# A change to a kernel

A Trainium2 kernel in raw Bass. Each change is traced through the code before it is run; then its result is given, and at the end why.

## The inputs

From the reference program:

~~~python
D_MODEL = 2048
BATCH = 1
SEQ = 256
DEPTH = 1
GLA_HEADS = 4
GLA_KW = D_MODEL // 2
GLA_VW = D_MODEL
GLA_DK = GLA_KW // GLA_HEADS
GLA_DV = GLA_VW // GLA_HEADS
GATE_RANK = 16
GATE_NORM = 16.0
CHUNK = 64
CONV_W = D_MODEL
CONV_K = 3
FFN_HIDDEN = 4 * D_MODEL
EPS = 1e-6
_WIDTHS = (GLA_KW, GLA_KW, GLA_VW, GLA_VW, GATE_RANK, CONV_W, CONV_W, CONV_W, D_MODEL, D_MODEL)
IN_COLS = GLA_KW * 2 + GLA_VW * 2 + GATE_RANK + CONV_W * 3 + D_MODEL * 2
HEAD_DIM = 64
MIX_WIDTH = D_MODEL
N_HEADS_A = (MIX_WIDTH // 2) // HEAD_DIM
N_HEADS_B = (MIX_WIDTH // 2) // HEAD_DIM
WIDTH_A = N_HEADS_A * HEAD_DIM
WIDTH_B = N_HEADS_B * HEAD_DIM
IN_WIDTH = 4 * WIDTH_A + 4 * WIDTH_B
DILATED_CONFIGS = ((128, 1), (512, 4), (2048, 16))
NUM_BUCKETS = 32
T5_MAX_DISTANCE = 1024
GRID_W = 64
NA_ROWS = 8
NA_COLS = 16
NA_COL_BLOCKS = GRID_W // NA_COLS
NA_KEY_COLS = 2 * NA_COLS
DEEPNORM_ALPHA = (2.0 * DEPTH) ** 0.25
DEEPNORM_BETA = (8.0 * DEPTH) ** -0.25
LN_EPS = 1e-5
def setup_inputs(seed=0):
    out = dict(first_inputs(seed))
    for name, value in second_inputs(seed + 1).items():
        if name != "x":
            out[name + "_2"] = value
    return out
def setup_inputs(seed=0):
    import zlib
    import numpy as np
    out = dict(_drawn_inputs(seed))
    spreads = {}
    factors = {'b_gate': 8.0,
     'g_gla_norm': 8.0,
     'g_ffn': 3.442,
     'g_final': 2.777,
     't5_bias_2': 8.0,
     'na_rpb_2': 5.137,
     'ln_bias_2': 2.84}
    for name, (base, spread) in spreads.items():
        noise = np.random.default_rng([zlib.crc32(name.encode()), seed]).standard_normal(out[name].shape)
        drawn = base * np.exp(spread * noise) if base else spread * noise
        out[name] = jnp.asarray(drawn.astype(out[name].dtype))
    for name, factor in factors.items():
        out[name] = (out[name] * factor).astype(out[name].dtype)
    return out
~~~

## The kernel

This version passes the check below. Parts that the changes do not touch are left out, as marked.

~~~python
import numpy as np
import concourse.bass as bass
from concourse import mybir
from contextlib import ExitStack
D = 2048
EPS = 1e-6
LN_EPS = 1e-5
ALPHA = 2.0 ** 0.25
G_MIX, B_GATE, G_GLA, CONV, G_FFN, G_FIN = 0, 16, 24, 28, 76, 92
UNITS = ([("q", j) for j in range(2)] + [("k", j) for j in range(2)] + [("v", j) for j in range(4)]
         + [("ga", j) for j in range(4)] + [("r", j) for j in range(4)] + [("ya", j) for j in range(4)]
         + [(n, j) for j in range(4) for n in ("cc", "cx", "cb")]
         + [("gb", j) for j in range(4)] + [("yb", j) for j in range(4)] + [("wo", j) for j in range(4)]
         + [(n, 4 * q + j) for q in range(4) for n in ("up", "down") for j in range(4)]
         + [(n, g) for g in range(4) for n in ("q2", "k2", "v2")]
         + [("y", g) for g in range(4)] + [("out", j) for j in range(4)])
UI = {key: u for u, key in enumerate(UNITS)}
NS = 4 * len(UNITS)
LATER = {"q": ("turn_qk",), "k": ("turn_qk",), "r": ("turn_r",), "cx": ("turn_cx", "conv0", "conv1"), "cb": ("mul_cb",),
         "yb": ("turn_yb",), "wo": ("turn_wo",), "up": ("turn_up",), "q2": ("none", "turn_qk2"),
         "k2": ("turn_qk2",), "y": ("none", "turn_y")}
LEVELS = (128, 64, 32, 16, 8, 4, 2, 1)
def spans(m):
    if m == 0:
        return [(2, 0, 128)]
    return [(0, 0, 0), (1, 128, 128)]
# ... lines 27 to 96 left out
    if job in ("t5", "lr", "lr_turn", "lr_back"):
# ... lines 98 to 112 left out
def tmp_use(job, a):
    if job == "post" and UNITS[a][0] in ("q", "k", "r", "cc", "cb", "yb", "up", "q2", "k2", "y"):
        return [a]
    if job in ("turn_wo", "turn_x2"):
        return [a]
    return []
SN = {}
TN = {}
def number():
    order = [("vg",)] + [("x", g, b) for g in range(4) for b in range(2)] + [("vr",)]
    tmps = []
    for s in range(NS):
        for job, a in jobs(s):
            order += side_uses(job, a)
            tmps += tmp_use(job, a)
    for n, key in enumerate(order):
        SN[key] = n
    for n, u in enumerate(tmps):
        TN[u] = n
    return tmps
TMPS = number()
def two_block_program(nc, T, C, out):
# ... lines 135 to 137 left out
    ALU = mybir.AluOpType
    ACT = mybir.ActivationFunctionType
    AX = mybir.AxisListType
    ctx = ExitStack()
    with ctx:
        KB = 1024
# ... lines 144 to 150 left out
        def at(name, reg, off, shape, dt=f32):
            return nc.alloc_sbuf_tensor_at(name, shape, dt, offset=region[reg] + off)
        def small(name, shape, dt=f32, bytes_=4):
            n = bytes_
            for s in shape[1:]:
                n *= s
            t = nc.alloc_sbuf_tensor_at(name, shape, dt, offset=misc[0])
            misc[0] += (n + 31) // 32 * 32
            return t
        raw = [at(f"raw{i}", "raw", 8 * KB * i, [128, 4, 512]) for i in range(3)]
        whi = [at(f"whi{i}", "hi", 8 * KB * i, [128, 4, 512], f32r) for i in range(3)]
        wlo = [at(f"wlo{i}", "lo", 8 * KB * i, [128, 4, 512], f32r) for i in range(3)]
        A_hi, A_lo = (at("setA_" + n, "A", o, [128, 16, 256], f32r) for n, o in (("hi", 0), ("lo", 16 * KB)))
        B_hi, B_lo = (at("setB_" + n, "B", o, [128, 16, 256], f32r) for n, o in (("hi", 0), ("lo", 16 * KB)))
        tmp = [at(f"tmp{i}", "tmp", 4 * KB * i, [128, 2, 512]) for i in range(3)]
        X0 = at("X0", "X", 0, [128, 2, D])
        QK = at("QK", "X", 0, [128, 8, 256])
        SC = at("SC", "X", 8 * KB, [128, 3, 4, 128])
        X1 = at("X1", "X", 0, [128, 2, D])
        bia = [at(f"bia{i}", "X", 2 * KB * i, [128, 2, 256]) for i in range(2)]
        Sm = [at(f"Sm{i}", "X", 4 * KB + 2 * KB * i, [128, 2, 256]) for i in range(2)]
        PT = [at(f"PT{i}", "X", 8 * KB + 2 * KB * i, [128, 2, 256], f32r) for i in range(2)]
# ... lines 173 to 177 left out
        RB = at("RB", "X", 4 * KB, [16, 7, 128])
        t5t = at("t5t", "X", 8 * KB, [32, 16])
        VR = at("VR", "Y", 12 * KB + 64, [92, 128])
        VG = at("VG", "Y", 12 * KB + 576, [16, 128])
        GA = at("GA", "Y", 0, [128, 2, D])
        YT = at("YT", "Y", 0, [128, 16, 256])
        V = at("V", "V", 0, [128, 2, D])
        zp = at("zp", "V", 0, [128, 4, 258])
        uu = at("uu", "V", 5 * KB, [128, 4, 256])
        GB = at("GB", "V", 0, [128, 2, D])
# ... lines 188 to 194 left out
        DD = at("DD", "B", 24 * KB, [128, 8, 256])
# ... lines 196 to 212 left out
        VT = small("VT", [128, 108])
# ... lines 214 to 220 left out
        den = [small(f"den{i}", [128, 2]) for i in range(2)]
        rd = [small(f"rd{i}", [128, 2]) for i in range(2)]
# ... lines 223 to 228 left out
        acc = [[ctx.enter_context(nc.psum_tensor(f"acc{i}{t}", [128, 512], f32)) for t in range(2)] for i in range(2)]
        side = [ctx.enter_context(nc.psum_tensor(f"side{i}", [128, 512], f32)) for i in range(4)]
        t5_d = nc.dram_tensor("t5_scratch", [16, 128, 512], f32).ap()
        rb_d = nc.dram_tensor("rb_scratch", [16, 7, 64, 128], f32).ap()
        xs_d = nc.dram_tensor("x_scratch", [256, D], f32).ap()
        def sem(name):
            return ctx.enter_context(nc.semaphore(name))
        s_first = [sem(f"s_first{i}") for i in range(2)]
        s_raw = [sem(f"s_raw{i}") for i in range(3)]
        s_xin = [sem(f"s_xin{i}") for i in range(4)]
        s_id, s_vg, s_vr, s_c = sem("s_id"), sem("s_vg"), sem("s_vr"), sem("s_c")
        s_tab, s_rb, s_rbd, s_t5 = sem("s_tab"), sem("s_rb"), sem("s_rbd"), sem("s_t5")
        s_x1, s_gf, s_xs, s_mk, s_ln = sem("s_x1"), sem("s_gf"), sem("s_xs"), sem("s_mk"), sem("s_ln")
# ... lines 242 to 244 left out
        s_hi, s_lo = sem("s_hi"), sem("s_lo")
        s_mm = sem("s_mm")
        s_ev = [sem(f"s_ev{i}") for i in range(2)]
        s_full = [sem(f"s_full{i}") for i in range(4)]
        s_read = [sem(f"s_read{i}") for i in range(4)]
        s_th = sem("s_th")
        s_lvl, s_one, s_z, s_scz, s_z0 = (sem(n) for n in ("s_lvl", "s_one", "s_z", "s_scz", "s_z0"))
        s_sq = [sem(f"s_sq{i}") for i in range(3)]
        s_ms, s_rt, s_rstd = sem("s_ms"), sem("s_rt"), sem("s_rstd")
        s_wh, s_wl, s_as, s_g1, s_cum = sem("s_wh"), sem("s_wl"), sem("s_as"), sem("s_g1"), sem("s_cum")
# ... lines 255 to 258 left out
        s_mb, s_nm, s_ex = sem("s_mb"), sem("s_nm"), sem("s_ex")
        s_pn, s_ph, s_pl = sem("s_pn"), sem("s_ph"), sem("s_pl")
# ... lines 261 to 263 left out
        s_dv, s_ac, s_po = sem("s_dv"), sem("s_ac"), sem("s_po")
        def full(*key):
            n = SN[key]
            return s_full[n % 4], n // 4 + 1
        def seen(*key):
            n = SN[key]
            return s_read[n % 4], n // 4 + 1
        def mm_done(u):
            return s_mm, 4 * u + 4
        def evacuated(u):
            return s_ev[u % 2], 2 * (u // 2) + 2
        def split_done(s):
            return 4 + s
        def arrived(s):
            return s_raw[s % 3], 16 * (s // 3 + (s % 3 > 0))
        def bias_in(h):
            return s_bia[h % 2], sum(32 if i < 16 else 64 for i in range(h % 2, h + 1, 2))
        def tmp_of(u):
            return tmp[TN[u] % 3]
        def tmp_free(u):
            n = TN[u] - 3
            if n < 0:
                return s_lvl, 1
            kind, j = UNITS[TMPS[n]]
            if kind == "wo":
                return s_sq[1], 2 * j + 2
            if kind == "down":
                return s_sq[2], 2 * (j - 12) + 2
            if kind == "cc":
                return full("turn", TMPS[n] + 1, 1)
            return full("turn", TMPS[n], 1)
        def hi_lo_of(u):
            kind, j = UNITS[u]
            if kind in ("ya", "yb", "up", "q2", "k2", "v2", "y"):
                return B_hi, B_lo
            return A_hi, A_lo
        def ready(u, kk):
            kind, j = UNITS[u]
            part = kk // 2
            if u == 0:
                return seen("x", kk // 4, part % 2)
            if kind == "ya" and j == 0:
                return seen("turn", UI["r", kk // 4], part % 2)
            if kind == "yb" and j == 0:
                return s_cv, part + 1
            if kind == "wo" and j == 0:
                return seen("turn", UI["yb", kk // 4], part % 2)
            if kind == "up" and j == 0:
                return seen("turn", UI["wo", kk // 4], part % 2)
            if kind == "down" and j % 4 == 0:
                return seen("turn", UI["up", j + kk // 4], part % 2)
            if kind == "q2" and j == 0:
                return seen("turn", UI["down", 12 + kk // 4], part % 2)
            if kind == "out" and j == 0:
                return s_yl, part + 1
            return None
# ... lines 320 to 333 left out
        def weights(s):
            kind, j = UNITS[s // 4]
            r0 = 512 * (s % 4)
            c0 = 512 * j
            if kind in ("q", "k", "v", "r", "ga", "gb", "cb", "cc", "cx"):
                w = w_in
                c0 += {"q": 0, "k": 1024, "v": 2048, "r": 4096, "cb": 6160, "cc": 8208, "cx": 10256, "ga": 12304,
                       "gb": 14352}[kind]
            elif kind in ("q2", "k2", "v2", "y"):
                w = w2
                c0 = 512 * (j % 2) + {"q2": 0, "k2": 1024, "v2": 2048, "y": 3072}[kind] + (0 if j < 2 else 4096)
            elif kind == "up":
                w = T["w_ffn_up"][0]
            elif kind == "down":
                w = T["w_ffn_down"][0]
                c0 = 512 * (j % 4)
                r0 += 2048 * (j // 4)
            else:
                w = T[{"ya": "w_gla_out", "yb": "w_conv_out", "wo": "w_o", "out": "w_out_2"}[kind]][0]
            return w[r0:r0 + 512, c0:c0 + 512].rearrange("(k p) n -> p k n", p=128)
        x_v = T["x"].rearrange("a (t p) d -> (a p) t d", p=128)
        o_v = out.rearrange("a (t p) d -> (a p) t d", p=128)
        xs_v = xs_d.rearrange("(t p) d -> p t d", p=128)
        def asf(ap):
            return ap.bitcast(f32)
        def two(ap):
            return ap.rearrange("p (a b) -> p a b", a=2)
        def sync(e):
            def load_x(g):
                e.dma_start(X0[:, :, 512 * g:512 * g + 512], x_v[:, :, 512 * g:512 * g + 512]).then_inc(s_xin[g], 16)
            load_x(0)
            for i in range(2):
                e.dma_start(raw[0][:, 2 * i:2 * i + 2, :], weights(0)[:, 2 * i:2 * i + 2, :]).then_inc(s_first[i], 16)
            load_x(1)
            e.dma_start(raw[1][:, :, :], weights(1)).then_inc(s_raw[1], 16)
            load_x(2)
            e.dma_start(raw[2][:, :, :], weights(2)).then_inc(s_raw[2], 16)
            load_x(3)
            for s in range(NS):
                if s + 3 < NS:
                    e.wait_ge(s_lo, split_done(s))
                    e.dma_start(raw[s % 3][:, :, :], weights(s + 3)).then_inc(s_raw[s % 3], 16)
                if s == 4 * UI["yb", 3] + 3:
                    e.wait_ge(*full("mix", 3, 1))
                    e.wait_ge(s_t5, 128)
                    e.wait_ge(s_rbd, 112)
                    e.dma_start(X1[:, :, :], x_v).then_inc(s_x1, 16)
            for t in range(2):
                for j in (0, 1, 3, 2):
                    if j == 3:
                        e.wait_ge(s_op, t + 1)
                    else:
                        e.wait_ge(s_od, 3 * t + (0, 1, 2).index(j) + 1)
                    e.dma_start(o_v[:, t, 512 * j:512 * j + 512], X2[:, t, 512 * j:512 * j + 512]).then_inc(s_out, 16)
            e.wait_ge(s_out, 128)
            e.wait_ge(s_xs, 32)
            e.wait_ge(s_t5, 128)
            e.wait_ge(s_rbd, 112)
        def pool(e):
            po = 0
            e.dma_start(VG[:, :], T["g_mix"].rearrange("o (r c) -> (o r) c", c=128)).then_inc(s_vg, 16)
            e.wait_ge(s_xin[2], 16)
            row = 0
            for name in ("b_gate", "g_gla_norm", "conv_w", "g_ffn", "g_final"):
# ... lines 398 to 406 left out
                row += n
            e.dma_start(tmp[2][:, :, :], C["lvl"].rearrange("p (a m) t -> p a (m t)", a=2)).then_inc(s_c, 16)
            e.dma_start(wlr[:, :, :], w_in[:, 6144:6160].rearrange("(k p) n -> p k n", p=128)).then_inc(s_c, 16)
            e.dma_start(wgu[:, :], T["w_gate_up"][0]).then_inc(s_c, 16)
            e.wait_ge(s_c, 48)
            e.tensor_copy(lvl[:, :, :], tmp[2][:, :, :].rearrange("p a (m t) -> p (a m) t", t=128)).then_inc(s_lvl, 1)
            e.memset(ones[:, :], 1.0).then_inc(s_one, 1)
            def fetch_bias(h):
# ... lines 415 to 508 left out
        def scalar(e):
# ... lines 510 to 512 left out
            n = SN["vg",]
            e.activation(VT[:, 0:16], side[n % 4][:, 0:16], ACT.Copy).then_inc(s_read[n % 4], 1)
            e.wait_ge(*seen("vg"))
            def split(s):
                r = s % 3
                if s == 0:
                    for k in range(4):
                        e.wait_ge(s_first[k // 2], 16)
                        e.activation(whi[0][:, k, :], raw[0][:, k, :], ACT.Copy).then_inc(s_hi, 1)
                    return
                e.wait_ge(*arrived(s))
                if s >= 3:
                    e.wait_ge(s_mm, s - 2)
                e.activation(whi[r][:, :, :], raw[r][:, :, :], ACT.Copy).then_inc(s_hi, 1)
            def hi_of(key, dst, b):
                n = SN[key]
                e.wait_ge(*full(*key))
                e.activation(dst[:, 2 * b:2 * b + 2, :], two(side[n % 4][:, :]), ACT.Copy).then_inc(s_th, 1)
            def hi_scaled(key, dst, col, b):
                n = SN[key]
                e.wait_ge(*full(*key))
                for j in range(2):
                    g = VT[:, col + 2 * b + j:col + 2 * b + j + 1]
                    h = e.activation(dst[:, 2 * b + j, :], side[n % 4][:, 256 * j:256 * j + 256], ACT.Copy, scale=g)
                h.then_inc(s_th, 1)
            def turn_x(g):
                for b in range(2):
                    hi_scaled(("x", g, b), A_hi[:, 4 * g:4 * g + 4, :], G_MIX + 4 * g, b)
            def copies(u, dst, scale):
                for b in range(2):
                    n = SN["turn", u, b]
                    e.wait_ge(*full("turn", u, b))
                    e.activation(dst[:, 2 * b:2 * b + 2, :], two(side[n % 4][:, :]), ACT.Copy,
                                 scale=scale).then_inc(s_read[n % 4], 1)
            def squares(u, i, j):
                tm = tmp_of(u)
                e.wait_ge(*evacuated(u))
                e.wait_ge(*tmp_free(u))
                for t in range(2):
                    e.activation(tm[:, t, :], X1[:, t, 512 * j:512 * j + 512], ACT.Square,
                                 accum_out=ssq[i][:, t, j:j + 1]).then_inc(s_sq[i], 1)
            def root(n):
                e.wait_ge(s_ms, n + 1)
                e.activation(sst[n][:, :], sst[n][:, :], ACT.Sqrt).then_inc(s_rt, 1)
            def post(u):
# ... lines 558 to 562 left out
                if kind in ("q", "k", "cc", "cb", "q2", "k2"):
                    rs = rstd[2] if kind in ("q2", "k2") else rstd[0]
                    e.wait_ge(s_rstd, 3 if kind in ("q2", "k2") else 1)
                    e.wait_ge(*tmp_free(u))
                    e.activation(tmp_of(u)[:, 0, :], a0[:, :], ACT.Copy, scale=rs[:, 0:1]).then_inc(ev, 1)
                elif kind == "v":
                    e.wait_ge(s_rstd, 1)
                    e.activation(V[:, 0, 512 * j:512 * j + 512], a0[:, :], ACT.Copy, scale=rstd[0][:, 0:1]).then_inc(ev, 1)
                elif kind in ("ga", "gb"):
                    if kind == "gb":
# ... lines 573 to 594 left out
                                     scale=rstd[2][:, t:t + 1]).then_inc(s_vh, 1)
                elif kind == "out" and j == 2:
                    e.activation(lrs[:, :], sst[2][:, :], ACT.Sqrt).then_inc(s_ac, 1)
            turn_x(0)
            split(0)
            for s in range(NS):
                if s == 0:
                    turn_x(1)
                    split(1)
                    turn_x(2)
                if s + 2 < NS:
                    split(s + 2)
                if s == 1:
                    turn_x(3)
                    n = SN["vr",]
                    e.wait_ge(*full("vr"))
                    e.activation(VT[:, 16:108], side[n % 4][:, 0:92], ACT.Copy).then_inc(s_read[n % 4], 1)
                    e.wait_ge(*seen("vr"))
                for job, a in jobs(s):
                    if job == "square":
                        for g in range(4):
                            e.wait_ge(s_xin[g], 16)
                        for h in range(2):
                            if a == 1:
# ... lines 619 to 623 left out
                    elif job == "t5":
                        n = SN["t5",]
                        e.wait_ge(*full("t5"))
                        e.activation(t5v[:, :], side[n % 4][0:16, :], ACT.Copy).then_inc(s_read[n % 4], 1)
                    elif job == "lr_split":
                        e.wait_ge(s_c, 48)
                        e.activation(wlr_hi[:, :, :], wlr[:, :, :], ACT.Copy).then_inc(s_wh, 1)
                    elif job in ("lr", "lr_back"):
                        n = SN[job,]
                        e.wait_ge(*full(job))
                        e.activation(lrT[:, :], side[n % 4][0:16, 0:256], ACT.Copy).then_inc(s_read[n % 4], 1)
                    elif job == "lr_turn":
                        n = SN[job,]
# ... lines 637 to 725 left out
                    elif job == "att":
                        if a % 2 and a >= 3:
# ... lines 728 to 730 left out
                            e.activation(YT[0:64, p, :], side[n % 4][0:64, 0:256], ACT.Copy)
                            e.activation(YT[64:128, p, :], side[n % 4][0:64, 256:512], ACT.Copy).then_inc(s_read[n % 4], 1)
                        for h in ((a - 2, a - 1) if a >= 2 and a % 2 == 0 else ()):
                            n = SN["probs", h]
                            e.wait_ge(*full("probs", h))
                            if h >= 2:
                                e.wait_ge(*full("values", h // 2 - 1))
                            e.activation(PT[h % 2][:, :, :], two(side[n % 4][:, :]), ACT.Copy).then_inc(s_ph, 1)
                        for h in ((a, a + 1) if a < 32 and a % 2 == 0 else ()):
                            b = h % 2
                            e.wait_ge(s_nm, h + 1)
                            for t in range(2):
                                e.activation(Sm[b][:, t, :], Sm[b][:, t, :], ACT.Exp, bias=nmx[b][:, t:t + 1],
                                             accum_out=den[b][:, t:t + 1]).then_inc(s_ex, 1)
                    elif job == "post":
                        post(a)
# ... lines 747 to 753 left out
        def vector(e):
            dv = 0
            th = 0
            e.wait_ge(*seen("vg"))
            def split(s):
                r = s % 3
                if s == 0:
                    for k in range(4):
                        e.wait_ge(s_hi, k + 1)
                        e.tensor_tensor(wlo[0][:, k, :], raw[0][:, k, :], asf(whi[0][:, k, :]),
                                        ALU.subtract).then_inc(s_lo, 1)
                    return
                e.wait_ge(s_hi, split_done(s))
                e.tensor_tensor(wlo[r][:, :, :], raw[r][:, :, :], asf(whi[r][:, :, :]), ALU.subtract).then_inc(s_lo, 1)
            def lo_of(key, lo, hi, b):
                nonlocal th
                n = SN[key]
                th += 1
                e.wait_ge(s_th, th)
                e.tensor_tensor(lo[:, 2 * b:2 * b + 2, :], two(side[n % 4][:, :]), asf(hi[:, 2 * b:2 * b + 2, :]),
                                ALU.subtract).then_inc(s_read[n % 4], 1)
            def lo_scaled(key, lo, hi, col, b):
                nonlocal th
                n = SN[key]
                th += 1
                e.wait_ge(s_th, th)
                for j in range(2):
                    g = VT[:, col + 2 * b + j:col + 2 * b + j + 1]
                    d = e.scalar_tensor_tensor(out=lo[:, 2 * b + j, :], in0=side[n % 4][:, 256 * j:256 * j + 256], scalar=g,
                                               in1=asf(hi[:, 2 * b + j, :]), op0=ALU.mult, op1=ALU.subtract)
                d.then_inc(s_read[n % 4], 1)
            def turn_x(g):
                for b in range(2):
                    lo_scaled(("x", g, b), A_lo[:, 4 * g:4 * g + 4, :], A_hi[:, 4 * g:4 * g + 4, :], G_MIX + 4 * g, b)
            def rms(n):
                nonlocal dv
                count = (2, 4, 4)[n]
                e.wait_ge(s_sq[n], 2 * count)
                e.tensor_reduce(sst[n][:, :], ssq[n][:, :, 0:count], AX.X, ALU.add).then_inc(s_dv, 1)
                dv += 1
                e.wait_ge(s_dv, dv)
                e.tensor_scalar(sst[n][:, :], sst[n][:, :], 1.0 / D, EPS, ALU.mult, ALU.add).then_inc(s_ms, 1)
                e.wait_ge(s_rt, n + 1)
                e.reciprocal(rstd[n][:, :], sst[n][:, :]).then_inc(s_rstd, 1)
            def land(m):
                for i, (o, ss, t0) in enumerate(spans(m)):
                    n = SN["gram", m, i]
                    ps = side[n % 4][:, :].rearrange("p (h t) -> p h t", h=4)
                    e.wait_ge(*full("gram", m, i))
                    e.wait_ge(s_scz, 1)
                    if m == 0:
                        e.tensor_copy(SC[:, o, :, :], ps).then_inc(s_read[n % 4], 1)
                    else:
                        mk = lvl[:, 7 if m < 0 else m - 1, :].unsqueeze(1).to_broadcast([128, 4, 128])
                        e.wait_ge(s_lvl, 1)
                        e.copy_predicated(SC[:, o, :, :], mk, ps).then_inc(s_read[n % 4], 1)
# ... lines 810 to 824 left out
            def post(u):
# ... lines 826 to 865 left out
                elif kind in ("wo", "down"):
                    if kind == "wo":
                        e.wait_ge(s_x1, 16)
                    for t in range(2):
                        xv = X1[:, t, 512 * (j % 4):512 * (j % 4) + 512]
                        e.tensor_tensor(xv, acc[u % 2][t][:, :], xv, ALU.add).then_inc(ev, 1)
                elif kind == "up":
                    e.wait_ge(s_rstd, 2)
                    e.wait_ge(*tmp_free(u))
                    e.tensor_scalar(tmp_of(u)[:, 1, :], a1[:, :], rstd[1][:, 1:2], 0.0, ALU.mult, ALU.max).then_inc(ev, 1)
                elif kind == "v2":
                    if j == 3:
                        e.wait_ge(*full("scores", 23))
                    for t in range(2):
                        e.wait_ge(s_vh, 2 * j + t + 1)
                        e.scalar_tensor_tensor(out=vlo[j][:, t, :], in0=acc[u % 2][t][:, :], scalar=rstd[2][:, t:t + 1],
                                               in1=asf(vhi[j][:, t, :]), op0=ALU.mult, op1=ALU.subtract).then_inc(ev, 1)
                elif kind == "out":
                    e.wait_ge(s_x2[j], 16)
                    for t in range(2):
# ... lines 886 to 890 left out
                        e.wait_ge(ev, 2 * (u // 2) + t + 1)
                        e.bn_stats(bst[:, t, j, :], xv).then_inc(s_dv, 1)
                        dv += 1
                        if j == 3:
                            e.wait_ge(s_dv, dv)
                            e.bn_aggr(mv[:, t, :], bst[:, t, :, :].rearrange("p a b -> p (a b)")).then_inc(s_dv, 1)
                            dv += 1
                            finish(t)
            def finish(t):
                v, r, m = lvar[:, t:t + 1], lrs[:, t:t + 1], nmu[:, t:t + 1]
                e.wait_ge(s_dv, dv)
                e.tensor_scalar(v, mv[:, t, 1:2], LN_EPS, None, ALU.add).then_inc(s_var, 1)
                e.wait_ge(s_sd, t + 1)
                e.reciprocal(r, v).then_inc(s_rs, 1)
                e.wait_ge(s_rs, t + 1)
                e.scalar_tensor_tensor(out=m, in0=mv[:, t, 0:1], scalar=-1.0, in1=r, op0=ALU.mult,
                                       op1=ALU.mult).then_inc(s_nmu, 1)
                e.wait_ge(s_ln, 32)
                for j in range(3):
                    xv = X2[:, t, 512 * j:512 * j + 512]
                    gn, bi = lngB[:, 512 * j:512 * j + 512], lnbB[:, 512 * j:512 * j + 512]
                    last_stage(xv, gn, bi, t, r)
            def last_stage(xv, gn, bi, t, r):
                nonlocal dv
                e.scalar_tensor_tensor(out=xv, in0=xv, scalar=mv[:, t, 0:1], in1=gn, op0=ALU.subtract,
                                       op1=ALU.mult).then_inc(s_dv, 1)
                dv += 1
                e.wait_ge(s_dv, dv)
                e.scalar_tensor_tensor(out=xv, in0=xv, scalar=r, in1=bi, op0=ALU.mult, op1=ALU.add).then_inc(s_od, 1)
            turn_x(0)
            split(0)
            for s in range(NS):
                if s == 0:
                    turn_x(1)
                    split(1)
                    turn_x(2)
                if s + 2 < NS:
                    split(s + 2)
                if s == 1:
                    turn_x(3)
                    e.wait_ge(*seen("vr"))
                for job, a in jobs(s):
                    if job == "rms":
                        rms(a)
                    elif job == "lr_split":
                        e.wait_ge(s_wh, 1)
                        e.tensor_tensor(wlr_lo[:, :, :], wlr[:, :, :], asf(wlr_hi[:, :, :]), ALU.subtract).then_inc(s_wl, 1)
                    elif job == "gate":
                        for b in range(4):
# ... lines 940 to 946 left out
                    elif job == "logsig":
                        e.wait_ge(s_as, 1)
                        e.scalar_tensor_tensor(out=QK[:, :, :], in0=DD[:, :, :], scalar=0.0, in1=QK[:, :, :], op0=ALU.min,
                                               op1=ALU.subtract).then_inc(s_g1, 1)
                    elif job == "scan":
                        e.wait_ge(s_g1, 1)
# ... lines 953 to 1035 left out
                    elif job == "att":
                        for h in ((a - 2, a - 1) if a >= 2 and a % 2 == 0 else ()):
# ... lines 1038 to 1041 left out
                            e.wait_ge(s_ph, h + 1)
                            e.tensor_tensor(PTl[h // 8][b][:, :, :], two(side[n % 4][:, :]), asf(PT[b][:, :, :]),
                                            ALU.subtract).then_inc(s_read[n % 4], 1)
                        for h in ((a - 1, a) if a < 32 and a % 2 else ()):
                            b = h % 2
                            e.wait_ge(s_ex, 2 * h + 2)
                            e.reciprocal(rd[b][:, :], den[b][:, :]).then_inc(s_dv, 1)
                            dv += 1
                            e.wait_ge(s_dv, dv)
                            for t in range(2):
                                d = e.tensor_scalar(Sm[b][:, t, :], Sm[b][:, t, :], rd[b][:, t:t + 1], None, ALU.mult)
                            d.then_inc(s_pn, 1)
                        for h in ((a, a + 1) if a < 32 and a % 2 == 0 else ()):
                            b = h % 2
                            n = SN["scores", h]
# ... lines 1057 to 1065 left out
                            e.wait_ge(*seen("scores", h))
                            e.tensor_reduce(mx[b][:, :], Sm[b][:, :, :], AX.X, ALU.max).then_inc(s_dv, 1)
                            dv += 1
                            e.wait_ge(s_dv, dv)
                            e.tensor_scalar(nmx[b][:, :], mx[b][:, :], -1.0, None, ALU.mult).then_inc(s_nm, 1)
                    elif job == "post":
                        post(a)
        def tensor(e):
            def take(key):
                n = SN[key]
                if n >= 4:
                    e.wait_ge(s_read[n % 4], n // 4)
                return side[n % 4], s_full[n % 4]
            def vectors(key, src, n):
                bank, done = take(key)
                e.transpose(bank[:, 0:n], src[:, :], ident[0:n, 0:n]).then_inc(done, 1)
            def products(s, tiles=(0, 1), ks=range(4)):
                u, c, r = s // 4, s % 4, s % 3
                hi, lo = hi_lo_of(u)
                if c == 0 and ks[0] == 0 and u >= 2:
                    e.wait_ge(*evacuated(u - 2))
                for k in ks:
                    kk = 4 * c + k
                    if kk % 2 == 0 and ready(u, kk):
                        e.wait_ge(*ready(u, kk))
                    if s == 0:
                        e.wait_ge(s_lo, k + 1)
                    elif k == ks[0]:
                        e.wait_ge(s_lo, split_done(s))
                    for t in tiles:
                        o = acc[u % 2][t][:, :]
                        xh, xl = hi[:, kk, 128 * t:128 * t + 128], lo[:, kk, 128 * t:128 * t + 128]
                        e.matmul(o, xl, whi[r][:, k, :], start=kk == 0, stop=False)
                        e.matmul(o, xh, wlo[r][:, k, :], start=False, stop=False)
                        f = e.matmul(o, xh, whi[r][:, k, :], start=False, stop=kk == 15)
                if k == 3 and (s < NS - 3 or s == NS - 1):
                    f.then_inc(s_mm, 1)
            def turn(key, b, src):
                bank, done = take(key)
                for j in range(2):
                    for t in range(2):
                        f = e.transpose(bank[:, 256 * j + 128 * t:256 * j + 128 * t + 128], src(t, 2 * b + j), ident[:, :])
                f.then_inc(done, 1)
            def turn_x(g):
                e.wait_ge(s_xin[g], 16)
                for b in range(2):
                    turn(("x", g, b), b, lambda t, j: X0[:, t, 512 * g + 128 * j:512 * g + 128 * j + 128])
            def gram(m):
                if m < 0:
                    for n in range(2):
                        for j in range(2):
                            for b in range(2):
                                e.wait_ge(*seen("turn", UI["qk"[n], j], b))
                    lh, rh = kT, qT
                else:
                    e.wait_ge(s_kq, 2 * m + 2)
                    lh = rh = QK
                for i, (o, ss, t0) in enumerate(spans(m)):
                    bank, done = take(("gram", m, i))
                    for h in range(4):
                        for dd in range(2):
                            j = 2 * h + dd
                            f = e.matmul(bank[:, 128 * h:128 * h + 128], lh[:, j, ss:ss + 128], rh[:, j, t0:t0 + 128],
                                         start=dd == 0, stop=dd == 1)
                    f.then_inc(done, 1)
            def mix(h):
                vh = slice(512 * h, 512 * h + 512)
                if h == 0:
                    for i in range(2):
                        e.wait_ge(*seen("gram", 7, i))
                    for j in range(4):
                        e.wait_ge(*evacuated(UI["v", j]))
                bank, done = take(("mix", h, 0))
                e.matmul(bank[:, :], SC[:, 0, h, :], V[:, 0, vh], start=True, stop=True).then_inc(done, 1)
                bank, done = take(("mix", h, 1))
                e.matmul(bank[:, :], SC[:, 2, h, :], V[:, 0, vh], start=True, stop=False)
                e.matmul(bank[:, :], SC[:, 1, h, :], V[:, 1, vh], start=False, stop=True).then_inc(done, 1)
# ... lines 1143 to 1161 left out
            def probs(h):
                b = h % 2
                e.wait_ge(s_pn, h + 1)
                bank, done = take(("probs", h))
                for s in range(2):
                    for t in range(2):
                        f = e.transpose(bank[:, 256 * s + 128 * t:256 * s + 128 * t + 128],
                                        Sm[b][:, t, 128 * s:128 * s + 128], ident[:, :])
                f.then_inc(done, 1)
# ... lines 1171 to 1181 left out
                                         x[:, s, 128 * j + 64 * i:128 * j + 64 * i + 64],
                                         y[i][:, s, :], start=s == 0 and n == 0, stop=s == 1 and n == 2)
                f.then_inc(done, 1)
            e.wait_ge(s_id, 16)
            e.wait_ge(s_vg, 16)
            vectors(("vg",), VG, 16)
            turn_x(0)
            for s in range(NS):
                if s == 0:
                    products(0, ks=(0,))
                    turn_x(1)
                    products(0, ks=(1, 2))
                    turn_x(2)
                    products(0, ks=(3,))
                elif s == 1:
                    products(1, ks=(0,))
                    turn_x(3)
                    products(1, ks=(1, 2, 3))
                    e.wait_ge(s_vr, 80)
                    vectors(("vr",), VR, 92)
                elif s < NS - 3:
# ... lines 1203 to 1207 left out
                for job, a in jobs(s):
                    if job == "t5":
                        bank, done = take(("t5",))
                        e.wait_ge(s_tab, 32)
                        e.matmul(bank[0:16, :], t5t[:, :], oneh[:, :], start=True, stop=True).then_inc(done, 1)
                    elif job == "lr":
                        e.wait_ge(s_wl, 1)
# ... lines 1215 to 1303 left out
_INS = ["x", "g_mix", "w_in", "w_gate_up", "b_gate", "g_gla_norm", "w_gla_out", "conv_w", "w_conv_out", "w_o", "g_ffn",
        "w_ffn_up", "w_ffn_down", "g_final", "w_in_2", "w_out_2", "t5_bias_2", "na_rpb_2", "ln_gain_2", "ln_bias_2"]
def kernel(**inputs):
# ... lines 1307 to 1311 left out
    arrays, T, C = {}, {}, {}
    for name in _INS:
        a = _np.ascontiguousarray(inputs[name])
        arrays[f"in_{name}"] = a
        T[name] = nc.dram_tensor(f"in_{name}", a.shape, _mybir.dt.from_np(a.dtype), kind="ExternalInput").ap()
    for name, a in shape_constants().items():
        arrays[f"const_{name}"] = a
        C[name] = nc.dram_tensor(f"const_{name}", a.shape, _mybir.dt.from_np(a.dtype), kind="ExternalInput").ap()
    out = nc.dram_tensor("out", (1, 256, 2048), _mybir.dt.float32, kind="ExternalOutput").ap()
# ... lines 1321 to 1324 left out
~~~

## The check

Each version is built for the chip and then run in the instruction-level simulator with its race detector on. The run must end, and the outputs must be finite and agree with the reference within bounds. A version can fail by a data race, a semaphore race, a deadlock, NaN or inf, wrong values, a read of memory that it has not written, or a refusal by the build. The simulator fills memory that was never written with NaN and refuses most reads of bytes that still belong to an earlier tile. The race detector takes semaphore waits and drains, with what follows from them, as order. Queue order serves between TensorE's matmuls and transposes, except in the row-tile case below; on another engine it does not order a compute instruction's write after an earlier compute instruction's read, whatever the distance. It also counts as data races, when nothing orders them, two engines on one PSUM bank and 32-partition quadrant, reads included; two matmuls from different row tiles of one tiling mode into one bank and quadrant; and two Pool instructions in which different Q7 cores both read or both write the same 16 partitions, the cores being counted from each operand's start partition. A wait on an engine's compute instruction covers its earlier compute instructions. Most reads of SBUF or PSUM bytes last written under another tensor's name are refused, padding included.

## Change 1, to the kernel above

~~~diff
--- before.py
+++ after.py
@@ -233,9 +233,9 @@
         xs_d = nc.dram_tensor("x_scratch", [256, D], f32).ap()
         def sem(name):
             return ctx.enter_context(nc.semaphore(name))
-        s_first = [sem(f"s_first{i}") for i in range(2)]
+        s_first = [[sem(f"s_first{s}{i}") for i in range(2)] for s in range(2)]
         s_raw = [sem(f"s_raw{i}") for i in range(3)]
-        s_xin = [sem(f"s_xin{i}") for i in range(4)]
+        s_xa, s_xin = sem("s_xa"), [sem(f"s_xin{i}") for i in range(4)]
         s_id, s_vg, s_vr, s_c = sem("s_id"), sem("s_vg"), sem("s_vr"), sem("s_c")
         s_tab, s_rb, s_rbd, s_t5 = sem("s_tab"), sem("s_rb"), sem("s_rbd"), sem("s_t5")
         s_x1, s_gf, s_xs, s_mk, s_ln = sem("s_x1"), sem("s_gf"), sem("s_xs"), sem("s_mk"), sem("s_ln")
@@ -248,6 +248,7 @@
         s_full = [sem(f"s_full{i}") for i in range(4)]
         s_read = [sem(f"s_read{i}") for i in range(4)]
         s_th = sem("s_th")
+        s_zero = sem("s_zero")
         s_lvl, s_one, s_z, s_scz, s_z0 = (sem(n) for n in ("s_lvl", "s_one", "s_z", "s_scz", "s_z0"))
         s_sq = [sem(f"s_sq{i}") for i in range(3)]
         s_ms, s_rt, s_rstd = sem("s_ms"), sem("s_rt"), sem("s_rstd")
@@ -273,9 +274,9 @@
         def evacuated(u):
             return s_ev[u % 2], 2 * (u // 2) + 2
         def split_done(s):
-            return 4 + s
+            return 7 + s if s > 0 else 4
         def arrived(s):
-            return s_raw[s % 3], 16 * (s // 3 + (s % 3 > 0))
+            return s_raw[s % 3], 16 * (s // 3 + (s % 3 > 1))
         def bias_in(h):
             return s_bia[h % 2], sum(32 if i < 16 else 64 for i in range(h % 2, h + 1, 2))
         def tmp_of(u):
@@ -361,11 +362,16 @@
         def sync(e):
             def load_x(g):
                 e.dma_start(X0[:, :, 512 * g:512 * g + 512], x_v[:, :, 512 * g:512 * g + 512]).then_inc(s_xin[g], 16)
-            load_x(0)
-            for i in range(2):
-                e.dma_start(raw[0][:, 2 * i:2 * i + 2, :], weights(0)[:, 2 * i:2 * i + 2, :]).then_inc(s_first[i], 16)
+            def load_half(s, i):
+                e.dma_start(raw[s][:, 2 * i:2 * i + 2, :], weights(s)[:, 2 * i:2 * i + 2, :]).then_inc(s_first[s][i], 16)
+            e.dma_start(VG[:, :], T["g_mix"].rearrange("o (r c) -> (o r) c", c=128)).then_inc(s_vg, 16)
+            e.dma_start(X0[:, :, 0:256], x_v[:, :, 0:256]).then_inc(s_xa, 16)
+            load_half(0, 0)
+            e.dma_start(X0[:, :, 256:512], x_v[:, :, 256:512]).then_inc(s_xin[0], 16)
+            load_half(0, 1)
             load_x(1)
-            e.dma_start(raw[1][:, :, :], weights(1)).then_inc(s_raw[1], 16)
+            load_half(1, 0)
+            load_half(1, 1)
             load_x(2)
             e.dma_start(raw[2][:, :, :], weights(2)).then_inc(s_raw[2], 16)
             load_x(3)
@@ -391,7 +397,6 @@
             e.wait_ge(s_rbd, 112)
         def pool(e):
             po = 0
-            e.dma_start(VG[:, :], T["g_mix"].rearrange("o (r c) -> (o r) c", c=128)).then_inc(s_vg, 16)
             e.wait_ge(s_xin[2], 16)
             row = 0
             for name in ("b_gate", "g_gla_norm", "conv_w", "g_ffn", "g_final"):
@@ -515,11 +520,6 @@
             e.wait_ge(*seen("vg"))
             def split(s):
                 r = s % 3
-                if s == 0:
-                    for k in range(4):
-                        e.wait_ge(s_first[k // 2], 16)
-                        e.activation(whi[0][:, k, :], raw[0][:, k, :], ACT.Copy).then_inc(s_hi, 1)
-                    return
                 e.wait_ge(*arrived(s))
                 if s >= 3:
                     e.wait_ge(s_mm, s - 2)
@@ -535,8 +535,11 @@
                     g = VT[:, col + 2 * b + j:col + 2 * b + j + 1]
                     h = e.activation(dst[:, 2 * b + j, :], side[n % 4][:, 256 * j:256 * j + 256], ACT.Copy, scale=g)
                 h.then_inc(s_th, 1)
-            def turn_x(g):
-                for b in range(2):
+            def split_part(s, k):
+                e.wait_ge(s_first[s][k // 2], 16)
+                e.activation(whi[s][:, k, :], raw[s][:, k, :], ACT.Copy).then_inc(s_hi, 1)
+            def turn_x(g, parts=(0, 1)):
+                for b in parts:
                     hi_scaled(("x", g, b), A_hi[:, 4 * g:4 * g + 4, :], G_MIX + 4 * g, b)
             def copies(u, dst, scale):
                 for b in range(2):
@@ -595,23 +598,27 @@
                                      scale=rstd[2][:, t:t + 1]).then_inc(s_vh, 1)
                 elif kind == "out" and j == 2:
                     e.activation(lrs[:, :], sst[2][:, :], ACT.Sqrt).then_inc(s_ac, 1)
-            turn_x(0)
-            split(0)
+            turn_x(0, (0,))
+            split_part(0, 0)
+            turn_x(0, (1,))
+            for k in range(1, 4):
+                split_part(0, k)
+            turn_x(1)
+            for k in range(4):
+                split_part(1, k)
             for s in range(NS):
-                if s == 0:
-                    turn_x(1)
-                    split(1)
-                    turn_x(2)
                 if s + 2 < NS:
                     split(s + 2)
-                if s == 1:
-                    turn_x(3)
+                if s < 2:
+                    turn_x(s + 2)
+                if s == 2:
                     n = SN["vr",]
                     e.wait_ge(*full("vr"))
                     e.activation(VT[:, 16:108], side[n % 4][:, 0:92], ACT.Copy).then_inc(s_read[n % 4], 1)
                     e.wait_ge(*seen("vr"))
                 for job, a in jobs(s):
                     if job == "square":
+                        e.wait_ge(s_xa, 16)
                         for g in range(4):
                             e.wait_ge(s_xin[g], 16)
                         for h in range(2):
@@ -754,15 +761,10 @@
         def vector(e):
             dv = 0
             th = 0
+            e.memset(tmp[0][:, 0, :], 0.0).then_inc(s_zero, 1)
             e.wait_ge(*seen("vg"))
             def split(s):
                 r = s % 3
-                if s == 0:
-                    for k in range(4):
-                        e.wait_ge(s_hi, k + 1)
-                        e.tensor_tensor(wlo[0][:, k, :], raw[0][:, k, :], asf(whi[0][:, k, :]),
-                                        ALU.subtract).then_inc(s_lo, 1)
-                    return
                 e.wait_ge(s_hi, split_done(s))
                 e.tensor_tensor(wlo[r][:, :, :], raw[r][:, :, :], asf(whi[r][:, :, :]), ALU.subtract).then_inc(s_lo, 1)
             def lo_of(key, lo, hi, b):
@@ -782,8 +784,11 @@
                     d = e.scalar_tensor_tensor(out=lo[:, 2 * b + j, :], in0=side[n % 4][:, 256 * j:256 * j + 256], scalar=g,
                                                in1=asf(hi[:, 2 * b + j, :]), op0=ALU.mult, op1=ALU.subtract)
                 d.then_inc(s_read[n % 4], 1)
-            def turn_x(g):
-                for b in range(2):
+            def split_part(s, k):
+                e.wait_ge(s_hi, 4 * s + k + 1)
+                e.tensor_tensor(wlo[s][:, k, :], raw[s][:, k, :], asf(whi[s][:, k, :]), ALU.subtract).then_inc(s_lo, 1)
+            def turn_x(g, parts=(0, 1)):
+                for b in parts:
                     lo_scaled(("x", g, b), A_lo[:, 4 * g:4 * g + 4, :], A_hi[:, 4 * g:4 * g + 4, :], G_MIX + 4 * g, b)
             def rms(n):
                 nonlocal dv
@@ -896,6 +901,16 @@
                             e.bn_aggr(mv[:, t, :], bst[:, t, :, :].rearrange("p a b -> p (a b)")).then_inc(s_dv, 1)
                             dv += 1
                             finish(t)
+            def divide(h):
+                nonlocal dv
+                b = h % 2
+                e.wait_ge(s_ex, 2 * h + 2)
+                e.reciprocal(rd[b][:, :], den[b][:, :]).then_inc(s_dv, 1)
+                dv += 1
+                e.wait_ge(s_dv, dv)
+                for t in range(2):
+                    d = e.tensor_scalar(Sm[b][:, t, :], Sm[b][:, t, :], rd[b][:, t:t + 1], None, ALU.mult)
+                d.then_inc(s_pn, 1)
             def finish(t):
                 v, r, m = lvar[:, t:t + 1], lrs[:, t:t + 1], nmu[:, t:t + 1]
                 e.wait_ge(s_dv, dv)
@@ -917,17 +932,24 @@
                 dv += 1
                 e.wait_ge(s_dv, dv)
                 e.scalar_tensor_tensor(out=xv, in0=xv, scalar=r, in1=bi, op0=ALU.mult, op1=ALU.add).then_inc(s_od, 1)
-            turn_x(0)
-            split(0)
+            turn_x(0, (0,))
+            split_part(0, 0)
+            turn_x(0, (1,))
+            for k in range(1, 4):
+                split_part(0, k)
+            turn_x(1)
+            for k in range(4):
+                split_part(1, k)
             for s in range(NS):
-                if s == 0:
-                    turn_x(1)
-                    split(1)
-                    turn_x(2)
+                for job, a in jobs(s):
+                    if job == "att" and a < 32 and a % 2:
+                        divide(a - 1)
+                        divide(a)
                 if s + 2 < NS:
                     split(s + 2)
-                if s == 1:
-                    turn_x(3)
+                if s < 2:
+                    turn_x(s + 2)
+                if s == 2:
                     e.wait_ge(*seen("vr"))
                 for job, a in jobs(s):
                     if job == "rms":
@@ -1042,15 +1064,6 @@
                             e.wait_ge(s_ph, h + 1)
                             e.tensor_tensor(PTl[h // 8][b][:, :, :], two(side[n % 4][:, :]), asf(PT[b][:, :, :]),
                                             ALU.subtract).then_inc(s_read[n % 4], 1)
-                        for h in ((a - 1, a) if a < 32 and a % 2 else ()):
-                            b = h % 2
-                            e.wait_ge(s_ex, 2 * h + 2)
-                            e.reciprocal(rd[b][:, :], den[b][:, :]).then_inc(s_dv, 1)
-                            dv += 1
-                            e.wait_ge(s_dv, dv)
-                            for t in range(2):
-                                d = e.tensor_scalar(Sm[b][:, t, :], Sm[b][:, t, :], rd[b][:, t:t + 1], None, ALU.mult)
-                            d.then_inc(s_pn, 1)
                         for h in ((a, a + 1) if a < 32 and a % 2 == 0 else ()):
                             b = h % 2
                             n = SN["scores", h]
@@ -1088,8 +1101,8 @@
                     kk = 4 * c + k
                     if kk % 2 == 0 and ready(u, kk):
                         e.wait_ge(*ready(u, kk))
-                    if s == 0:
-                        e.wait_ge(s_lo, k + 1)
+                    if s < 2:
+                        e.wait_ge(s_lo, 4 * s + k + 1)
                     elif k == ks[0]:
                         e.wait_ge(s_lo, split_done(s))
                     for t in tiles:
@@ -1106,9 +1119,15 @@
                     for t in range(2):
                         f = e.transpose(bank[:, 256 * j + 128 * t:256 * j + 128 * t + 128], src(t, 2 * b + j), ident[:, :])
                 f.then_inc(done, 1)
+            def zeros(n):
+                for i in range(n):
+                    e.matmul(acc[1][0][:, 0:256], tmp[0][:, 0, 0:128], tmp[0][:, 0, 0:256], start=True, stop=True)
             def turn_x(g):
-                e.wait_ge(s_xin[g], 16)
                 for b in range(2):
+                    if g > 0 or b > 0:
+                        e.wait_ge(s_xin[g], 16)
+                    else:
+                        e.wait_ge(s_xa, 16)
                     turn(("x", g, b), b, lambda t, j: X0[:, t, 512 * g + 128 * j:512 * g + 128 * j + 128])
             def gram(m):
                 if m < 0:
@@ -1186,17 +1205,20 @@
             e.wait_ge(s_vg, 16)
             vectors(("vg",), VG, 16)
             turn_x(0)
+            zeros(2)
             for s in range(NS):
                 if s == 0:
-                    products(0, ks=(0,))
+                    products(0, ks=(0, 1))
                     turn_x(1)
-                    products(0, ks=(1, 2))
+                    products(0, ks=(2, 3))
+                elif s == 1:
+                    products(1, ks=(0, 1))
                     turn_x(2)
-                    products(0, ks=(3,))
-                elif s == 1:
-                    products(1, ks=(0,))
+                    products(1, ks=(2, 3))
+                elif s == 2:
+                    products(2, ks=(0,))
                     turn_x(3)
-                    products(1, ks=(1, 2, 3))
+                    products(2, ks=(1, 2, 3))
                     e.wait_ge(s_vr, 80)
                     vectors(("vr",), VR, 92)
                 elif s < NS - 3:
~~~

### Trace

1. The hunks in order.
- `s_first` becomes 2×2; `s_xa` and `s_zero` are new.
- `split_done(s)` becomes `7 + s` (4 for s = 0); `arrived` uses `s % 3 > 1`.
- `sync`: the `VG` load moves here from `pool`; `X0` columns 0:256 signal `s_xa` and 256:512 signal `s_xin[0]`; `raw[0]` and `raw[1]` load in halves.
- `scalar`: `split_part`, `turn_x(g, parts)`, a new order, the `vr` copy at s = 2, and `square` waits `s_xa`.
- `vector`: `memset(tmp[0][:, 0, :], 0.0)` increments `s_zero`; `split_part`; `divide` moves ahead of `split(s + 2)`; the `vr` wait moves to s = 2.
- `tensor`: per-k `s_lo` waits for s < 2; `zeros(n)` reads `tmp[0]` and writes `acc[1][0]`; `turn_x` waits `s_xa` for (0, 0); `zeros(2)` is called; the prologue extends to s = 2.

2. Counts on `s_hi` and `s_lo`. `split_part` gives 4 increments for s = 0 and 4 for s = 1, so 8 in all. `split(2)` makes 9 = `split_done(2)`, `split(3)` makes 10, and `split(NS-1)` makes 7 + NS − 1. `split_done(0)` = 4 and `split_done(1)` = 8. Vector waits `s_hi >= 4 * s + k + 1`: (0,0) gives 1 and (1,3) gives 8. `products` waits the same numbers on `s_lo`. `sync` reloads `raw[0]` at `s_lo` 4 and `raw[1]` at 8, after Vector's last read, which itself follows Scalar's read through `s_hi`. The counts agree.

3. `arrived`. `raw[1]`'s first load no longer increments `s_raw[1]`. s = 2: 16·(0+1) = 16, the prologue load. s = 3: 16. s = 4: 16, the first load on `s_raw[1]`. s = 5: 32. s = 7: 32. Each matches its load count. Every `s_first[s][i]` carries one DMA, so no wait can be met by another transfer.

4. The split `X0` load. `turn(("x", 0, 0))` calls `src(t, 2 * b + j)` with values 0 and 1, columns 0:256, under `s_xa`. For b = 1 the values are 2 and 3, columns 256:512, under `s_xin[0]`. `square` waits `s_xa` and all four `s_xin`. The `VG` load keeps `s_vg` and TensorE's `e.wait_ge(s_vg, 16)`. Pool's first printed wait, `s_xin[2]`, is still fed. Each printed reader has its own transfer's wait.

5. Can the prologue deadlock? `SN`: vg = 0, x(g,b) = 1 + 2g + b, vr = 9.
- `products(0, ks=(0, 1))` needs seen x(0,0) and `s_lo` 1, 2. Scalar runs x(0,0), part (0,0), x(0,1), parts 1–3; these need only TensorE's `turn_x(0)`, already issued, and the `s_first[0]` loads, which `sync` issues with no wait ahead of them.
- `turn_x(1)`: n = 3 has no wait; n = 4 waits `s_read[0] >= 1`, the vg copy.
- `products(0, ks=(2, 3))` needs x(0,1) and `s_lo` 3, 4. `s_mm` becomes 1.
- `products(1, ...)`: kk = 4 needs x(1,0), kk = 6 needs x(1,1), `s_lo` 5–8; all come before Scalar's loop.
- `turn_x(2)`: n = 5, 6 wait `s_read[1]`, `s_read[2]` at 1, given by x(0,0) and x(0,1).
- Scalar at s = 0 runs `split(2)`, then `turn_x(2)`. `products(2, ks=(0,))` needs x(2,0) and `s_lo` 9; both arrive.
- Scalar at s = 1: `split(3)` waits `s_mm >= 1`, met; `turn_x(3)` follows TensorE's turn at s = 2. `products(2, ks=(1, 2, 3))` waits `s_lo` 9 and x(2,1).
- vr (n = 9) waits `s_read[1] >= 2`, from x(2,0). Scalar at s = 2: `split(4)` waits `s_mm >= 2`, met, then `full("vr")`.
No cycle shows. `s_th` runs in the same order on Scalar and Vector. Whether `jobs(0)` or `jobs(1)` holds a job needing a later turn or `VT[:, 16:108]` is in `jobs`, left out.

6. The new pair on `tmp[0]`. The writer is `e.memset(tmp[0][:, 0, :], 0.0).then_inc(s_zero, 1)`, Vector's first instruction. The readers are two `e.matmul(acc[1][0][:, 0:256], tmp[0][:, 0, 0:128], tmp[0][:, 0, 0:256], start=True, stop=True)`. Operands are legal: fp32 SBUF inputs, K = 128, M = 128, 256 columns in one bank. What orders the read after the write? `s_zero` is new, so every use is in the diff: the declaration and the `then_inc`. No `wait_ge(s_zero, ...)` exists, in `zeros` or before it.

7. Does another wait imply it? TensorE's waits before `zeros(2)` are:
- `s_id` at 16 and `s_vg` at 16, both DMA counts.
- `take` for n = 0, 1, 2, which skips its wait since `n >= 4` fails.
- `s_xa` and `s_xin[0]`, both loads that `sync` issues with no wait ahead of them.
`s_id`'s producer is left out, but the change does not touch it, and the memset is new. None of the printed waits comes from Vector. TensorE's first wait on Vector is `ready(0, 0)` = seen x(0,0) inside `products(0)`, after `zeros(2)`. The Trainium skill, Trainium Architecture — The Big Picture, states that engines run in parallel and synchronise only through semaphores. The memset writes columns 0:512 of `tmp[0][:, 0, :]` and the matmuls read 0:256: the same bytes, two engines, no order. In time the memset has no wait ahead of it, while `zeros` follows several DMAs and eight transposes, so the bytes most likely already hold zeros under the name `tmp0`. The fault then shows as an unordered pair rather than an unwritten read.

8. `acc[1][0]` after `zeros`. Unit 1's first matmul has `start=kk == 0` over all 512 columns and follows in TensorE queue order, which the check accepts. The Trainium skill, PSUM — Partial Sum Buffer, states that a first matmul clears the bank's bits and overwrites, so nothing from `zeros` survives. The evacuation is in `post`, partly left out.

9. The next writer of `tmp[0]`. `TN` = 0 falls to unit q0, whose printed wait `tmp_free` returns `s_lvl, 1`, which says nothing about `zeros`. Order after those reads can come from a wait on unit 0's matmuls, which come later in TensorE's queue; the head of `post` is left out. Scalar's `split(3)` waits `s_mm >= 1`, an instruction after `zeros`, and covers Scalar's write. Vector's `split(3)` waits `s_hi` 10 and inherits it.

10. `divide` ahead of `split(s + 2)`. It waits `s_ex >= 2h + 2` for h = a − 1, a with a odd: a = 1 needs 2 and 4, a = 31 needs 62 and 64. Scalar gives these at job a − 1, after `s_nm`, which Vector gives at job a − 1. For odd a the old block had no printed work ahead of it, since the other loops need even a. The move is safe if att a − 1 lies in an earlier s; `jobs` is left out. The `dv` count follows emission order through `nonlocal`, and all waits moved with the block.

11. Weighing. Counts, halves and the prologue close in steps 2 to 5. The missing order in steps 6 and 7 holds on every schedule and is met near the start, before anything that depends on `jobs` or on attention. The forecast is a data race between the memset of `tmp[0]` and the first `zeros` matmul; an unwritten read is the less likely form.

Verdict before the run: it fails with a data race (chance of passing: 4 in 100).

### Result

The version failed with a data race.

~~~text
RaceCondition: Single-core race (core 0)
READ(tmp0_62) without proper synchronization with prior op WRITE(tmp0_62) which is DVE instruction #1, but this READ is only synchronized with DVE instructions through #0.
Prior Instruction I-3522 : DVE Memset out=[dt.float32@tmp0_62_set:[[1024, 128], [1, 512]]] mode=Const constant=0  update:S[s_zero]++1
Current Instruction I-5753 :  PE Matmult out=[dt.float32@acc10_set:[[512, 128], [1, 256]]] in=[dt.float32@tmp0_62_set:[[1024, 128], [1, 256]], dt.float32@tmp0_62_set:[[1024, 128], [1, 128]]] start_tensor_calc=True stop_tensor_calc=True tile_size=(128, 128) tile_position=(0, 0) 
~~~

## Trying a fix

Steps 6 and 7 of the trace found this fault. The message's WRITE is `e.memset(tmp[0][:, 0, :], 0.0)`, DVE instruction #1, which updates `s_zero`; its READ is the `zeros` matmul into `acc10`, synchronized with DVE only through #0. The repair is the missing wait for `s_zero` at 1 inside `zeros`.

~~~diff
--- before.py
+++ after.py
@@ -1121,4 +1121,5 @@
                 f.then_inc(done, 1)
             def zeros(n):
+                e.wait_ge(s_zero, 1)
                 for i in range(n):
                     e.matmul(acc[1][0][:, 0:256], tmp[0][:, 0, 0:128], tmp[0][:, 0, 0:256], start=True, stop=True)
~~~

The memset is the only producer of `s_zero`, so a wait at 1 orders both `zeros` matmuls after it. Vector issues the memset before any wait, so no deadlock is added. A hidden fault may remain: the next write of `tmp[0]`, ordered through unit 0's matmuls, likely in the left-out head of `post`, or the moved `divide` and the early jobs, which rest on the left-out `jobs`. These keep the chance short of certain. Chance of passing: 87 in 100.

The patched version passed the check.

The run confirms that `e.wait_ge(s_zero, 1)` gives the missing order and that the check finds nothing else; the patched version was not run on a chip. The patch cures the fault and adds no more order than needed. It gives up only the freedom of the `zeros` matmuls to run ahead of the memset. The wait stands inside `zeros`, so it covers every call, and the printed lines show one. The forecast's doubts about the head of `post` and `jobs` rested on left-out lines.

## Why change 1 failed

The rule that decides the case: a read on one engine of bytes that another engine wrote must be ordered after that write by a semaphore wait or a drain, or by what follows from them. It comes from the check's account of its race detector. Before the change these lines needed no protection: the memset and `zeros` are both new.

On a chip the pair is equally unordered, but the output would not suffer (not run): the product lands in `acc[1][0]`, and unit 1's first matmul has `start=kk == 0` over all 512 columns. The Trainium skill, PSUM — Partial Sum Buffer, says such a matmul clears the bits and overwrites.

The trace in hindsight. Steps 6 and 7 decided it. One count in step 7 is false: "eight transposes" precede `zeros`; there are nine, one in `vectors` and 2 × 4 in `turn_x(0)`. The message settles the doubt of steps 7 and 11: a race, not an unwritten read. Steps 5, 9 and 10 rested on left-out lines (`jobs`, the head of `post`); step 9's "`TN` = 0 falls to unit q0" depends on `jobs`. The patched version keeps those lines and passes, which closes these doubts for the simulator only. The trace named no second fault, and the run showed none.

To carry over. When a raw Bass change declares a semaphore, list its uses and check that a `wait_ge` on it stands ahead of the first reader on the other engine, or that another wait or a drain already gives that order. This holds for matmuls whose product is later overwritten, since the race detector checks their reads too.
